# A change to a kernel

A Trainium2 kernel in raw Bass. Each change is traced through the code before it is run; then its result is given, and at the end why.

## The inputs

From the reference program:

~~~python
D_MODEL = 1024
BATCH = 1
SEQ = 256
DEPTH = 1
RET_HEADS = 4
RET_QK_DIM = 128
RET_V_DIM = 256
RET_CHUNK = 128
RET_QK_W = RET_HEADS * RET_QK_DIM
RET_V_W = RET_HEADS * RET_V_DIM
NA_HEADS = 8
NA_HEAD_DIM = 64
NA_W = NA_HEADS * NA_HEAD_DIM
GRID_W = 64
NA_WIN_ROWS = 8
NA_WIN_COLS = 16
NA_Q_BLOCK_COLS = 16
NA_K_BLOCK_COLS = 32
NA_REL_ROWS = 2 * NA_WIN_ROWS - 1
NA_REL_COLS = 2 * NA_WIN_COLS - 1
D_FF = 2816
RMS_EPS = 1e-6
ROPE_BASE = 10000.0
NEG_INF = -1e30
MIX_SPLITS = (RET_QK_W, RET_QK_W, RET_V_W, RET_V_W, NA_W, NA_W, NA_W, D_MODEL, D_MODEL)
MIX_IN_W = sum(MIX_SPLITS)
DEPTH_2 = 2
N_MIXERS = 2
N_MOBA_LAYERS = (DEPTH_2 + 1) // 2
N_DIFF_LAYERS = DEPTH_2 // 2
MOBA_HEAD_DIM = 64
MOBA_HEADS = D_MODEL // MOBA_HEAD_DIM
MOBA_BLOCK = 256
MOBA_TOPK = 3
MOBA_Q_CHUNK = 16
DIFF_HEAD_DIM = 64
DIFF_HEADS = D_MODEL // (2 * DIFF_HEAD_DIM)
DIFF_Q_BLOCK = 128
D_FF_2 = 4 * D_MODEL
ROPE_THETA = 500000.0
MOBA_ROT = MOBA_HEAD_DIM // 4
LN_EPS = 1e-5
def setup_inputs(seed=0):
    out = dict(first_inputs(seed))
    for name, value in second_inputs(seed + 1).items():
        if name != "x":
            out[name + "_2"] = value
    return out
def setup_inputs(seed=0):
    import zlib
    import numpy as np
    out = dict(_drawn_inputs(seed))
    spreads = {}
    factors = {'na_rel_bias': 8.0,
     'ffn2_post_norm': 3.357,
     'diff_lam_q1_2': 5.783,
     'diff_lam_k1_2': 4.168,
     'diff_lam_k2_2': 3.695,
     'diff_subln_g_2': 8.0}
    for name, (base, spread) in spreads.items():
        noise = np.random.default_rng([zlib.crc32(name.encode()), seed]).standard_normal(out[name].shape)
        drawn = base * np.exp(spread * noise) if base else spread * noise
        out[name] = __import__('jax').numpy.asarray(drawn.astype(out[name].dtype))
    for name, factor in factors.items():
        out[name] = (out[name] * factor).astype(out[name].dtype)
    return out
~~~

## The kernel

This version passes the check below. Parts that the changes do not touch are left out, as marked.

~~~python
from contextlib import ExitStack
import math
import numpy as np
import concourse.bass as bass
from concourse import mybir
ALU = mybir.AluOpType
ACT = mybir.ActivationFunctionType
AX = mybir.AxisListType
F32 = mybir.dt.float32
F32R = mybir.dt.float32r
U32 = mybir.dt.uint32
I32 = mybir.dt.int32
P = 128
SEQ = 256
NT = SEQ // P
D = 1024
KD = D // P
BANK = 512
# ... lines 19 to 27 left out
UNIT = 2048
RING = 6
AHEAD = 4
LEAD = 3
RET_H, RET_DK, RET_DV = 4, 128, 256
NA_H, NA_D = 8, 64
# ... lines 34 to 50 left out
U_FFN1 = 0
U_MIX = U_FFN1 + 3 * N_FF
# ... lines 53 to 73 left out
def quarter_bank(b, t, h):
    if b >= 1 and b - 1 in BY_UNIT:
        return 2 * t + h
    return (6, 7, 0, 1)[2 * t + h]
def first_chunk(c):
    return (quarter_bank(0, 0, 0), 5)[c // 2] * BANK + c % 2 * P
def quarter(b, t, h):
    return 4 * b + 2 * t + h + 1
def entry_quarter(b, t, h):
    return quarter(b, t, h) if b else 2 * h + t + 1
def by_pairs(b, t, h):
    return h == 0 and (1 <= b and t == 0 or b > S_MOBA)
def pair_no(b, t):
    return b if b <= S_MOBA else 2 * b + t - S_MOBA - 1
# ... lines 88 to 94 stand in the diff
MOBA_SLOTS = ATTENTION + [(10, ["H3", "O3"], ["S4"]), (11, ["S5"], ["W4", "S6"]), (12, ["O4", "W5", "S7"], ["O5", "W6"]),
                          (13, ["O6", "W7"], ["O7"]), (14, [], [])]
DIFF_SLOTS = ATTENTION + [(10, ["H3", "O3"], ["S4"]), (11, ["S5", "T0", "T1"], ["W4", "S6"]),
                          (12, ["O4", "W5", "S7"], ["O5", "W6"]), (13, ["O7"], ["T3"]), (14, [], [])]
# ... lines 99 to 108 left out
def ring_slot(u):
    return u % RING
def landed(u):
    return 32 * (u // RING + 1)
class Steps:
    def __init__(self, sem):
        self.sem, self.n = sem, 0
    def inc(self, ins):
        ins.then_inc(self.sem, 1)
        self.n += 1
    def wait(self, eng):
        eng.wait_ge(self.sem, self.n)
def two_blocks_kernel(nc, d, out):
    with ExitStack() as ctx:
        def sb(name, shape, dt=F32):
            return ctx.enter_context(nc.sbuf_tensor(name, shape, dt))
        def sem(name):
            return ctx.enter_context(nc.semaphore(name))
# ... lines 127 to 129 left out
        w_raw = sb("w_raw", [P, RING, UNIT])
        lo_w = at("lo_w", [P, RING, UNIT], w_base)
        hi_w = sb("hi_w", [P, RING, UNIT], F32R)
        x = sb("x", [P, NT, D])
        xT_both = sb("xT", [P, KD, 2, SEQ], F32R)
        xT_hi, xT_lo = xT_both[:, :, 0, :], xT_both[:, :, 1, :]
# ... lines 136 to 144 left out
        ident = sb("ident", [P, P])
# ... lines 146 to 150 left out
        vec_cols = sb("vec_cols", [P, 96])
# ... lines 152 to 178 left out
        ps = ctx.enter_context(nc.psum_tensor("ps", [P, 8 * BANK], F32))
        def bank(b, n=1):
            return ps[:, b * BANK:(b + n) * BANK]
        def part(off, n, t=None):
# ... lines 183 to 214 left out
        vec_rows, later_rows, adab_rows = area[0:32, 0:P], area[0:64, 4608:4608 + P], area[0:96, 4608 + P:4608 + 2 * P]
# ... lines 216 to 227 left out
        ada_mlp = part(4096, 2 * UNIT)
# ... lines 229 to 232 left out
        w_hi, w_lo, w_used = sem("w_hi"), sem("w_lo"), sem("w_used")
# ... lines 234 to 241 left out
        xT_done, xT_out, xT_lo_done = sem("xT_done"), sem("xT_out"), sem("xT_lo_done")
# ... lines 243 to 253 left out
        piece_done, mod_sums = sem("piece_done"), sem("mod_sums")
        vec_step, pool_step = sem("vec_step"), sem("pool_step")
        ld_ident, ld_x = sem("ld_ident"), [sem("ld_x0"), sem("ld_x1")]
# ... lines 257 to 262 stand in the diff
        exponent_done, decay_done = sem("exponent_done"), sem("decay_done")
        ret_s, ret_p, ret_y, ret_sq, ret_out = (sem("ret_" + n) for n in ("scores", "probs", "sums", "squares", "out"))
        gate_rg, gated, half_merged, merged = sem("gate_rg"), sem("gated"), sem("half_merged"), sem("merged")
# ... lines 266 to 275 left out
        block = ctx.enter_context(nc.Block())
        def wait_part(eng, s, t, n):
            if (t, n) == (1, 1):
                eng.wait_ge(w_used, LAST_UNIT[s] + 1)
            elif (t, n) == (1, 0) and s in BY_UNIT:
                eng.wait_ge(w_used, LAST_UNIT[s])
            else:
                eng.wait_ge(part_done, PARTS_BEFORE[s] + 2 * t + n + 1)
        def out_part(s, t, n):
            return bank(OUT_BANK[s] + 2 * t + n)
        def tile(t):
            return slice(t * P, (t + 1) * P)
        def half_cols(h):
            return slice(h * BANK, (h + 1) * BANK)
        @block.sync
        def _(sp):
            def slot_free(u):
                if u >= RING:
                    sp.wait_ge(w_used, u + 1 - RING)
            def unit(u, src, k):
                slot_free(u)
                dst = w_raw[:, ring_slot(u), :].rearrange("p (k n) -> p k n", k=k)
                sp.dma_start(dst, src).then_inc(w_landed[ring_slot(u)], 32)
            def swiglu_in(u, w, i, half):
                slot_free(u)
                dst = w_raw[:, ring_slot(u), :].rearrange("p (k g f) -> p k g f", k=4, g=2)
                for g in range(2):
                    src = w[:, 4 * half:4 * half + 4, g, i * FF_B:(i + 1) * FF_B]
                    sp.dma_start(dst[:, :, g, :], src).then_inc(w_landed[ring_slot(u)], 16)
            def swiglu(u0, w_in, w_out):
                w_in = w_in.rearrange("(k p) (g f) -> p k g f", p=P, g=2)
                w_out = w_out.rearrange("(b k p) n -> p b k n", p=P, k=2)
                def out_unit(u, i):
# ... lines 309 to 311 left out
                    sp.dma_start(dst, src).then_inc(w_landed[ring_slot(u)], 32)
# ... lines 313 to 367 left out
            sp.dma_start(ident[:, :], d["ident"]).then_inc(ld_ident, 16)
# ... lines 369 to 402 left out
        def _(pe):
            def low_ready(u):
                pe.wait_ge(w_lo, u + 1)
# ... lines 406 to 409 left out
            def in_unit(u, lhs, c0, banks, first, last, ch=None, part=False, tiles=range(NT), middle=None):
                low_ready(u)
                rhi = hi_w[:, ring_slot(u), :].rearrange("p (k n) -> p k n", k=4)
                rlo = lo_w[:, ring_slot(u), :].rearrange("p (k n) -> p k n", k=4)
                for t in tiles:
                    for k in range(4):
# ... lines 416 to 420 left out
                        mm = three(bank(banks[t]), lhs[0][:, c, tile(t)], lhs[1][:, c, tile(t)], rhi[:, k, :],
                                   rlo[:, k, :], first and k == 0, last and k == 3)
                    if t == NT - 1:
                        mm.then_inc(w_used, 1)
                    elif part:
                        mm.then_inc(part_done, 1)
            def down_part(u, h, c0, t, n, first, last):
                rhi = hi_w[:, ring_slot(u), :].rearrange("p (k n) -> p k n", k=2)
                rlo = lo_w[:, ring_slot(u), :].rearrange("p (k n) -> p k n", k=2)
                for k in range(2):
                    mm = three(bank(2 * t + n), h[0][:, h[2] + c0 + k, tile(t)], h[1][:, h[2] + c0 + k, tile(t)],
                               rhi[:, k, half_cols(n)], rlo[:, k, half_cols(n)], first and k == 0, last and k == 1)
                return mm
            def down_unit(u, h, c0, first):
                low_ready(u)
                for t in range(NT):
                    for n in range(2):
                        mm = down_part(u, h, c0, t, n, first, False)
                mm.then_inc(w_used, 1)
            def down_tail(s, units, last_T, src, lo_done=hidT_lo):
                (u, h, c0, b), rest = units[0], units[1:]
                low_ready(u)
# ... lines 443 to 450 left out
                for (u, h, c0, b), n in order:
                    low_ready(u)
                    pe.wait_ge(lo_done, b + 1)
                    mm = down_part(u, h, c0, 0, n, False, u == units[-1][0])
                    if u == units[-1][0]:
                        mm.then_inc(part_done, 1)
                for u, h, c0, b in units:
                    mm = down_part(u, h, c0, 1, 0, False, u == units[-1][0])
                mm.then_inc(part_done, 1)
                for i, (u, h, c0, b) in enumerate(units):
                    down_part(u, h, c0, 1, 1, False, u == units[-1][0]).then_inc(w_used, 1)
# ... lines 462 to 465 left out
            def x_quarter_T(b, t, h, src):
                if b == 0:
                    pe.wait_ge(ld_x[t], 16)
                elif b - 1 in RMS_STAGES:
                    pe.wait_ge(x_quarter, quarter(b - 1, t, h))
                else:
                    pe.wait_ge(z_quarter, quarter(b - 1 - S_MOBA, t, h))
                for c in range(4):
                    off = first_chunk(c) if (b, t, h) == (0, 0, 0) else quarter_bank(b, t, h) * BANK + c * P
# ... lines 475 to 496 stand in the diff
                        pe.wait_ge(xT_lo_done, entry_quarter(b, t, half))
                    mm = three(bank(4 + 2 * block + t), xT_hi[:, 4 * half + k, tile(t)], xT_lo[:, 4 * half + k, tile(t)],
# ... lines 499 to 504 stand in the diff
                    x_quarter_T(b, 1, 1, src)
                first_three = [(u0, 0, 0), (u0 + 1, 0, 1), (u0 + 2, 1, 0)]
                for u, block, half in first_three:
                    entry_unit(u, b, 0, block, half, second_tile_T if src is zt and block == 1 else None)
                    if src is x and half == 1:
                        second_tile_T()
                for u, block, half in first_three:
                    entry_unit(u, b, 1, block, half)
            def transposes(src, col0, n, off0):
                for c in range(n):
                    for t in range(NT):
                        off = off0 + c * SEQ + t * P
                        mm = pe.transpose(ps[:, off:off + P], src[:, t, col0 + c * P:col0 + (c + 1) * P], ident[:, :])
                return mm
# ... lines 519 to 527 left out
            def quadrant_sums(first, n, b):
                pe.wait_ge(piece_done, first + n)
                pe.matmul(ps[:, b * BANK:b * BANK + 16 * n], quad[:, :], piece_sums[:, 16 * first:16 * (first + n)],
                          start=True, stop=True).then_inc(mod_sums, 1)
            def later_vectors_T():
                pe.wait_ge(ld_vec2, VEC_LOADS_2)
                off = 2 * BANK
                pe.transpose(ps[:, off:off + 64], later_rows[0:64, 0:P], ident[0:64, 0:64])
                pe.transpose(ps[:, off + P:off + P + 96], adab_rows[:, :], ident[0:96, 0:96]).then_inc(vecT, 1)
            xT = (xT_hi, xT_lo)
# ... lines 538 to 566 left out
            def mlp(s, u0, b0, t0):
                def up_turned(j):
# ... lines 569 to 573 left out
                    low_ready(u)
                    whi = hi_w[:, ring_slot(u), :].rearrange("p (k f) -> p k f", k=KD)
                    wlo = lo_w[:, ring_slot(u), :].rearrange("p (k f) -> p k f", k=KD)
                    for f in range(2):
                        dst, cols = bank(pair + f), slice(f * P, (f + 1) * P)
                        for k in range(KD):
                            both = xT_both[:, k, :, :].rearrange("p s n -> p (s n)")
                            if k > 0:
                                pe.matmul(dst[:, 0:SEQ], wlo[:, k, cols], xT_hi[:, k, :], start=False, stop=False)
                            mm = pe.matmul(dst, whi[:, k, cols], both, start=k == 0, stop=k == KD - 1)
                            if k == 0:
                                pe.matmul(dst[:, 0:SEQ], wlo[:, k, cols], xT_hi[:, k, :], start=False, stop=False)
                    mm.then_inc(w_used, 1)
# ... lines 587 to 611 left out
                pair = 4 + 2 * (b % 2)
                in_unit(u0 + 2 * b + half, xT, 4 * half, [pair, pair + 1], half == 0, half == 1, tiles=tiles)
            def idle_products(n):
                for _ in range(n):
# ... lines 616 to 633 stand in the diff
                pe.wait_ge(headT_out, 3)
                if h >= 2:
                    pe.wait_ge(ret_p, h - 1)
                for m in range(NT):
                    off = (h % 2) * BANK + m * SEQ
                    mm = pe.matmul(ps[:, off:off + SEQ], kT[:, h, m * P:(m + 1) * P], qT[:, h, :],
                                   start=True, stop=True)
                mm.then_inc(ret_s, 1)
            def ret_outputs(h):
# ... lines 643 to 647 left out
                for t in range(NT):
                    for m in range(NT):
                        off = (2 + h % 2) * BANK + t * RET_DV
                        mm = pe.matmul(ps[:, off:off + RET_DV],
                                       ret_probs[h % 2][:, m * SEQ + t * P:m * SEQ + (t + 1) * P],
                                       v_nat[:, m, h * RET_DV:(h + 1) * RET_DV], start=m == 0, stop=m == NT - 1)
                mm.then_inc(ret_y, 1)
            def na_scores_of(pair):
# ... lines 656 to 659 left out
                for e in range(2):
                    row = slice(NA_D * e, NA_D * e + NA_D)
                    for t in range(NT):
                        off = e * BANK + t * SEQ
                        mm = pe.matmul(ps[:, off:off + SEQ], nqT[row, pair, t * P:(t + 1) * P], nkT[row, pair, :],
                                       start=True, stop=True)
                mm.then_inc(at_s, 2)
            def na_weights_T(h):
# ... lines 668 to 671 left out
                for m in range(NT):
                    for t in range(NT):
                        off = 2 * BANK + m * SEQ + t * P
                        src = na_probs[h % 2][:, t * SEQ + m * P:t * SEQ + (m + 1) * P]
                        mm = pe.transpose(ps[:, off:off + P], src, ident[:, :])
                mm.then_inc(at_t, 1)
            def na_outputs_of(pair):
# ... lines 679 to 681 left out
                for m in range(NT):
                    for e in range(2):
                        h = 2 * pair + e
                        mm = pe.matmul(ps[NA_D * e:NA_D * e + NA_D, 3 * BANK:3 * BANK + SEQ], nv[:, m, h * NA_D:(h + 1) * NA_D],
                                       na_probsT[e][:, m * SEQ:(m + 1) * SEQ], start=m == 0, stop=m == NT - 1)
                mm.then_inc(at_o, 2)
# ... lines 688 to 721 left out
            pe.wait_ge(ch_lo, CH_RET + KD)
# ... lines 723 to 741 left out
            def attention(s, u0, pb, hb, ab, ch_o, diff):
# ... lines 743 to 749 left out
                def scores(c):
# ... lines 751 to 753 left out
                    for e in range(2):
# ... lines 755 to 757 left out
                        mm = pe.matmul(ps[:, e * BANK + P:e * BANK + 3 * P], q2T[half][row, j, P:SEQ],
                                       k2T[half][row, j, :], start=True, stop=True)
                    mm.then_inc(at_s, 1)
# ... lines 761 to 765 left out
                def weights_T(c):
# ... lines 767 to 774 left out
                    for j in range(n):
                        off = 2 * BANK + j * P
                        mm = pe.transpose(ps[:, off:off + P], src[:, j * P:(j + 1) * P], ident[:, :])
                    mm.then_inc(at_t, 1)
                def outputs(c):
# ... lines 780 to 783 left out
                    if not diff:
# ... lines 785 to 789 left out
                        for e in range(2):
                            mm = pe.matmul(ps[mine[e], off + P:off + SEQ], v2[:, 1, v_of[e]],
# ... lines 792 to 814 left out
                def last_quarter(n, t, c):
                    u = u0 + 14 + n
                    rhi = hi_w[:, ring_slot(u), :].rearrange("p (k n) -> p k n", k=4)
                    rlo = lo_w[:, ring_slot(u), :].rearrange("p (k n) -> p k n", k=4)
                    for k in range(c, c + 2):
                        if t == 0:
                            pe.wait_ge(ch_lo, ch_o + 4 + k + 1)
                        mm = three(bank(4 + n + 2 * t), xT_hi[:, 4 + k, tile(t)], xT_lo[:, 4 + k, tile(t)],
# ... lines 823 to 871 left out
        def _(act):
# ... lines 873 to 877 left out
            def split_hi_half(u, h):
                cols = slice(h * UNIT // 2, (h + 1) * UNIT // 2)
# ... lines 880 to 889 left out
            def quarter_out(b, t, h, scale, offset=None):
                n = entry_quarter(b, t, h)
                act.wait_ge(xT_done, n)
                if n > 2:
                    act.wait_ge(xT_lo_done, n - 2)
                for c in range(4):
                    k = 4 * h + c
                    src = bank(quarter_bank(b, t, h))[:, c * P:(c + 1) * P]
                    dst = quarter_f32[quarter_buffer(b, t, h)][:, c * P:(c + 1) * P]
                    if offset is None:
                        ins = act.activation(dst, src, ACT.Copy, scale=scale[:, k:k + 1])
                    else:
                        ins = act.activation(dst, src, ACT.Identity, scale=scale[:, k:k + 1], bias=offset[:, k:k + 1])
                    if by_pairs(b, t, h) and c == 1:
                        ins.then_inc(xT_pair, 1)
                ins.then_inc(xT_out, 1)
# ... lines 906 to 953 left out
            def swiglu(u0, b0, n, between=None):
                def activation(b, i):
                    act.wait_ge(w_used, u0 + 2 if i == 0 else u0 + 3 * i + 1 + (i == N_FF - 1) * -1)
                    if i >= 1:
                        act.wait_ge(hid_done, b)
                    for t in range(NT):
                        pair = 4 + 2 * (i % 2)
                        ins = act.activation(act_s[:, t, 0:FF_B], ps[:, (pair + t) * BANK:(pair + t) * BANK + FF_B],
                                             ACT.Silu, scale=rstd_x[:, t:t + 1])
                    ins.then_inc(act_done, 1)
                def hidden_hi(b, i):
                    act.wait_ge(hidT, b + 1)
                    off = (4 + 2 * (i % 2)) * BANK
                    hi, _, c0 = ffn_hT[i % 3]
                    act.activation(hi[:, c0:c0 + 2, :], ps[:, off:off + 2 * SEQ].rearrange("p (c n) -> p c n", c=2),
                                   ACT.Copy).then_inc(hidT_hi, 1)
# ... lines 970 to 994 left out
            def mlp(u0, b0, t0):
                def activation(b, i):
                    act.wait_ge(w_used, u0 + 2 if i == 0 else u0 + 4 * i)
                    if i >= 1:
                        act.wait_ge(hid_done, b)
                    pair = 4 + 2 * (i % 2)
                    act.activation(act_s, bank(pair, 2).rearrange("p (t n) -> p t n", t=NT), ACT.Relu)\
                       .then_inc(act_done, 1)
                def hidden_hi(b, i):
                    act.wait_ge(hidT, b + 1)
                    pair = 4 + 2 * (i % 2)
                    hi, _, c0 = mlp_hT[i % 2]
                    act.activation(hi[:, c0:c0 + 4, :], bank(pair, 2).rearrange("p (c n) -> p c n", c=4),
                                   ACT.Copy).then_inc(hidT_hi, 1)
                def low_part(j):
                    act.wait_ge(w_used, u0 + turned_up(j) + 1)
                    if j >= 1:
                        act.wait_ge(up_sum, t0 + j)
                    pair = bank(4 + 2 * (j % 2), 2).rearrange("p (f s n) -> p f s n", f=2, s=2)
                    act.activation(turned_lo, pair[:, :, 1, :], ACT.Copy).then_inc(up_low, 1)
                def turned_hi(j):
                    act.wait_ge(up_sq, t0 + j + 1)
                    hi, _, c0 = turned_hT[j % 4]
                    act.activation(hi[:, c0:c0 + 2, :], turned_sq, ACT.Copy).then_inc(turned_hi_done, 1)
# ... lines 1019 to 1027 left out
                for j in range(N_TURN - 1):
                    low_part(j)
# ... lines 1030 to 1033 left out
                low_part(N_TURN - 1)
                split_hi(u0 + 31)
                turned_hi(N_TURN - 1)
                split_hi(u0 + 32)
# ... lines 1038 to 1047 stand in the diff
            act.wait_ge(vec_out, 1)
            act.wait_ge(xT_done, 1)
            for c in (2, 3):
# ... lines 1051 to 1070 stand in the diff
            def mix_out(b):
                name, j = MIX_BLOCKS[b]
                act.wait_ge(w_used, U_MIX + 2 * b + 2)
                if b == 0:
# ... lines 1075 to 1083 left out
                func = {"rg": ACT.Silu, "gr": ACT.Sigmoid, "gn": ACT.Sigmoid}.get(name, ACT.Copy)
                col = slice(j * BANK, (j + 1) * BANK)
                for t in range(NT):
                    dst = {"rq": stage[0][:, t, :], "rk": stage[1][:, t, :], "nq": stage[0][:, t, :],
                           "nk": stage[1][:, t, :], "rv": v_nat[:, t, col], "nv": nv[:, t, :],
                           "rg": silu_rg[j][:, t, :], "gr": g_ret[:, t, col], "gn": g_na[:, t, col]}[name]
                    ins = act.activation(dst, bank(4 + 2 * (b % 2) + t), func, scale=rstd_x[:, t:t + 1])
                ins.then_inc(proj_out, 1)
            u = U_MIX
            for slot in range(2 * N_MIX):
                if slot % 2 == 0 and slot >= 2:
                    mix_out(slot // 2 - 1)
                if 0 <= slot - 17 < NA_H:
# ... lines 1097 to 1100 left out
                    act.activation(na_probsT[h % 2], bank(2), ACT.Copy).then_inc(at_p, 1)
# ... lines 1102 to 1126 left out
                if 0 <= slot - 19 < NA_H and slot % 2 == 1:
                    pair = (slot - 19) // 2
                    act.wait_ge(at_o, 2 * pair + 2)
                    act.activation(hT_hi[:, pair, :], ps[:, 3 * BANK:3 * BANK + SEQ], ACT.Copy).then_inc(ch_act, 1)
# ... lines 1131 to 1143 left out
            def attention(u0, pb, hb, ab, ch_o, diff):
                def project_out(b):
                    name, j = QKV_BLOCKS[b]
                    n = 2 * j + (name == "k")
                    act.wait_ge(w_used, u0 + 2 * b + 2)
# ... lines 1149 to 1154 left out
                def weights_out(c):
# ... lines 1156 to 1159 left out
                    act.activation(dst[:, 0:n], ps[:, 2 * BANK:2 * BANK + n], ACT.Copy).then_inc(at_p, 1)
# ... lines 1161 to 1181 left out
                def modulation_rows(n):
                    act.wait_ge(mod_T, n + 1)
                    rows, off = (32, 3 * BANK + SEQ) if n else (64, 3 * BANK)
                    act.activation(mod_rows[0:rows, :], ps[0:rows, off:off + P], ACT.Copy).then_inc(mod_row, 1)
# ... lines 1186 to 1196 left out
                def last_heads_out():
                    act.wait_ge(headT, hb + 4)
                    act.wait_ge(headT_out, hb + 3)
                    act.activation(k2T[1], bank(0, 2).rearrange("p (c n) -> p c n", c=4), ACT.Copy).then_inc(headT_out, 1)
# ... lines 1201 to 1280 left out
        def _(vec):
            steps = Steps(vec_step)
# ... lines 1283 to 1291 left out
            def split_lo_half(u, h):
                cols = slice(h * UNIT // 2, (h + 1) * UNIT // 2)
                vec.wait_ge(w_hi, u + 1)
                ins = vec.tensor_tensor(lo_w[:, ring_slot(u), cols], w_raw[:, ring_slot(u), cols],
# ... lines 1296 to 1301 left out
            def chunk_los(first, n, off, hi, lo, dst0, scale=None):
                for k in range(n):
# ... lines 1304 to 1306 left out
                    if scale is None:
                        ins = vec.tensor_tensor(lo[:, dst0 + k, :], src, h, ALU.subtract)
                    else:
                        ins = vec.scalar_tensor_tensor(out=lo[:, dst0 + k, :], in0=src, scalar=scale[:, k:k + 1],
                                                       in1=h, op0=ALU.mult, op1=ALU.subtract)
                    ins.then_inc(ch_lo, 1)
            def quarter_split(b, t, h):
                src = quarter_f32[quarter_buffer(b, t, h)].rearrange("p (c n) -> p c n", c=4)
                hi, lo = xT_hi[:, 4 * h:4 * h + 4, tile(t)], xT_lo[:, 4 * h:4 * h + 4, tile(t)]
                if by_pairs(b, t, h):
                    vec.wait_ge(xT_pair, pair_no(b, t))
                    then(vec.tensor_copy(hi[:, 0:2, :], src[:, 0:2, :]))
                    vec.tensor_tensor(lo[:, 0:2, :], src[:, 0:2, :], hi[:, 0:2, :].bitcast(F32), ALU.subtract)\
                       .then_inc(xT_lo_pair, 1)
                    hi, lo, src = hi[:, 2:4, :], lo[:, 2:4, :], src[:, 2:4, :]
                vec.wait_ge(xT_out, entry_quarter(b, t, h))
                then(vec.tensor_copy(hi, src))
                vec.tensor_tensor(lo, src, hi.bitcast(F32), ALU.subtract).then_inc(xT_lo_done, 1)
# ... lines 1325 to 1358 left out
            def rms_finish(s, t):
                first, v = newton[:, 0, 3:4], newton[:, 1, 3:4]
# ... lines 1361 to 1465 left out
            def hidden_lo(b, i, chunks, h):
                hi, lo, c0 = h
# ... lines 1468 to 1471 left out
            def piece_half(p, half, buf):
                vec.wait_ge(mod_landed[half], 16 * p + 16)
                acc = piece_acc[:, 0, :]
                for k in range(4):
# ... lines 1476 to 1481 left out
                    else:
                        vec.wait_ge(mod_step, KD * p + c)
                        ins = vec.scalar_tensor_tensor(out=acc, in0=row, scalar=c_act[:, c:c + 1], in1=acc,
                                                       op0=ALU.mult, op1=ALU.add)
                    ins.then_inc(mod_step, 1)
            def piece_fold(p):
                vec.wait_ge(mod_step, KD * p + KD)
# ... lines 1489 to 1491 left out
            def mod_columns(n, b, c0, cols):
                vec.wait_ge(mod_sums, n)
                for g in range(4):
                    rows = slice(32 * g, 32 * g + 32)
                    src = ps[rows, b * BANK:b * BANK + 4 * cols].rearrange("p (c g) -> p c g", g=4)[:, :, g]
                    ins = vec.tensor_tensor(mod_cols[rows, c0:c0 + cols], src, adab_cols[rows, c0:c0 + cols], ALU.add)
                then(ins)
            def swiglu(u0, b0, first, p0, n_pieces, between=None, sums=None):
                def product(b, i):
# ... lines 1501 to 1503 left out
                    for t in range(NT):
                        off = (4 + 2 * (i % 2) + t) * BANK + FF_B
                        ins = vec.scalar_tensor_tensor(out=hid[:, t, 0:FF_B], in0=ps[:, off:off + FF_B],
# ... lines 1507 to 1546 left out
            def mlp(u0, b0, t0, s_before, p0=None):
# ... lines 1548 to 1559 left out
                def turned_low(j):
                    hi, lo, c0 = turned_hT[j % 4]
# ... lines 1562 to 1611 left out
            def mod_affine(j):
                layer, g = (0, 3) if j == 1 else (1, 3 * (j - 2))
                mods = mod_cols[:, :].rearrange("p (l g k) -> p l g k", l=2, g=6)
                ln_g = vec_cols[:, C_LNG:C_LNG + 4 * KD].rearrange("p (j k) -> p j k", k=KD)
                ln_b = vec_cols[:, C_LNB:C_LNB + 4 * KD].rearrange("p (j k) -> p j k", k=KD)
                vec.tensor_tensor(aff_a[:, j, :], ln_g[:, j - 1, :], mods[:, layer, g + 1, :], ALU.mult)
# ... lines 1618 to 1624 stand in the diff
                vec.wait_ge(ld_const, CONST_LOADS)
                then(vec.tensor_scalar(dk[:, 5, :], decay[:, :], -1.0, None, ALU.mult))
                vec.tensor_tensor(dk[:, 0, :], decay[:, :], dk[:, 5, :], ALU.max).then_inc(small_in, 1)
                for i in range(2):
# ... lines 1629 to 1645 left out
                then(vec.tensor_tensor(lam[:, 0:1], lam[:, 3:4], lam[:, 2:3], ALU.subtract))
                then(vec.tensor_scalar(lam[:, 0:1], lam[:, 0:1], -LAMBDA_INIT, None, ALU.add))
                then(vec.tensor_scalar(subln[:, :], subln[:, :], 1.0 - LAMBDA_INIT, None, ALU.mult))
            vec.memset(piece_acc[:, 0, :], 0.0).then_inc(still_zero, 1)
# ... lines 1650 to 1685 stand in the diff
                split_lo(u)
            vec.wait_ge(c_done, 1)
            swiglu(U_FFN1, B_FFN1, 1, 0, PIECES[0], small_vectors)
            after_rms(S_FFN1, U_MIX, row_ffn, 0.5)
            vec.wait_ge(ld_tab, 16 * 3)
            for slot in range(2 * N_MIX):
                if 0 <= slot - 15 < NA_H:
# ... lines 1693 to 1702 left out
                    then(vec.scalar_tensor_tensor(out=na_scores, in0=bank(h % 2), scalar=-NA_D ** -0.5,
                                                  in1=bias[h % 2].rearrange("p t n -> p (t n)"),
                                                  op0=ALU.mult, op1=ALU.subtract))
# ... lines 1706 to 1717 left out
                if slot in (2, 4):
# ... lines 1719 to 1722 left out
                    for t in range(NT):
# ... lines 1724 to 1731 left out
                        vec.tensor_tensor(a, tm[0], tm[1], ALU.subtract)
                        ins = vec.tensor_tensor(b, tm[2], tm[3], ALU.add)
# ... lines 1734 to 1765 left out
                if slot in (16, 18):
# ... lines 1767 to 1769 left out
                    col = slice(j * BANK, (j + 1) * BANK)
                    vec.tensor_tensor(y_nat[:, :, col], y_nat[:, :, col], silu_rg[j], ALU.mult).then_inc(gated, 1)
                if 0 <= slot - 19 < NA_H and slot % 2 == 1:
                    pair = (slot - 19) // 2
                    vec.wait_ge(ch_act, CH_NA + pair + 1)
                    vec.tensor_tensor(hT_lo[:, pair, :], ps[:, 3 * BANK:3 * BANK + SEQ], hT_hi[:, pair, :].bitcast(F32),
                                      ALU.subtract).then_inc(ch_lo, 1)
# ... lines 1777 to 1780 left out
            cols = [slice(0, BANK), slice(BANK, 2 * BANK)]
            chunk_los(CH_RET, KD, lambda k: k * SEQ, xT_hi, xT_lo, 0)
            split_lo(u + AHEAD)
            for n in range(2):
                vec.wait_ge(w_used, u + n + 1)
# ... lines 1786 to 1790 left out
            def merge(n):
                vec.wait_ge(w_used, u + 4 + 2 * n)
# ... lines 1793 to 1807 left out
            def attention(u0, pb, hb, ab, ch_o, diff):
# ... lines 1809 to 1824 left out
                def heads_out(n):
                    vec.wait_ge(headT, hb + n + 1)
                    dst = [q2T[0], k2T[0], q2T[1], k2T[1]][n]
                    vec.tensor_copy(dst, bank(0, 2).rearrange("p (c n) -> p c n", c=4)).then_inc(headT_out, 1)
# ... lines 1829 to 1843 left out
                def combine(c):
                    vec.wait_ge(at_e, ab + c + 1)
                    vec.wait_ge(at_t, ab + c)
                    first, second = total[:, c % 4, 0:NT], total[:, c % 4, NT:2 * NT]
# ... lines 1848 to 1852 left out
                    for t, cols in enumerate([slice(0, P), slice(P, 3 * P)]):
                        ins = vec.scalar_tensor_tensor(out=probs_w[:, cols], in0=probs[c % 2][:, 3 * P:6 * P][:, cols],
# ... lines 1855 to 1857 left out
                def shares(c):
# ... lines 1859 to 1863 left out
                    for t, cols in enumerate([slice(0, P), slice(P, 3 * P)]):
                        n = (t + 1) * P
                        ins = vec.tensor_tensor(both[:, :, cols], both[:, :, cols],
# ... lines 1867 to 1898 left out
                def outputs(c):
# ... lines 1900 to 1906 left out
                    else:
                        vec.wait_ge(ch_act, ch_o + c + 1)
                        hi, lo = (hT_hi, hT_lo) if c < 4 else (xT_hi, xT_lo)
# ... lines 1910 to 2003 left out
            def vector(dst, src):
                pool.dma_start(dst, src).then_inc(ld_vec2, 16)
# ... lines 2006 to 2095 left out
    tables = {"ident": np.eye(P, dtype=np.float32), "quad": np.tile(np.eye(32, dtype=np.float32), (4, 4))}
# ... lines 2097 to 2127 left out
~~~

## The check

Each version is built for the chip and then run in the instruction-level simulator with its race detector on. The run must end, and the outputs must be finite and agree with the reference within bounds. A version can fail by a data race, a semaphore race, a deadlock, NaN or inf, wrong values, a read of memory that it has not written, or a refusal by the build. The simulator fills memory that was never written with NaN and refuses most reads of bytes that still belong to an earlier tile. The race detector takes semaphore waits and drains, with what follows from them, as order. Queue order serves between TensorE's matmuls and transposes, except in the row-tile case below; on another engine it does not order a compute instruction's write after an earlier compute instruction's read, whatever the distance. It also counts as data races, when nothing orders them, two engines on one PSUM bank and 32-partition quadrant, reads included; two matmuls from different row tiles of one tiling mode into one bank and quadrant; and two Pool instructions in which different Q7 cores both read or both write the same 16 partitions, the cores being counted from each operand's start partition. A wait on an engine's compute instruction covers its earlier compute instructions. Most reads of SBUF or PSUM bytes last written under another tensor's name are refused, padding included.

## Change 1, to the kernel above

~~~diff
--- before.py
+++ after.py
@@ -88,7 +88,7 @@
 def quarter_buffer(b, t, h):
     return h if b else t
 C_F1, C_MIX, C_F2, C_C, C_LNG, C_LNB = 0, 8, 16, 24, 32, 64
-VEC_LOADS, VEC_LOADS_2, CONST_LOADS = 16 * 4, 16 * 3, 16 * 9
+VEC_LOADS, VEC_LOADS_2, CONST_LOADS = 16 * 3, 16 * 3, 16 * 9
 ATTENTION = [(0, [], []), (1, [], []), (2, [], []), (3, [], ["H0"]), (4, [], ["H1"]), (5, [], ["S0"]),
              (6, [], ["S1", "W0"]), (7, [], ["S2", "O0", "W1"]), (8, [], ["S3", "O1", "W2"]),
              (9, ["H2"], ["O2", "W3"])]
@@ -257,6 +257,7 @@
         table_zero, still_zero = sem("table_zero"), sem("still_zero")
         first_landed, first_hi, first_lo = sem("first_landed"), sem("first_hi"), sem("first_lo")
         first_x, first_x_hi = sem("first_x"), sem("first_x_hi")
+        ld_gain = sem("ld_gain")
         ld_vec, ld_vec2, ld_const, ld_row, ld_tab = sem("ld_vec"), sem("ld_vec2"), sem("ld_const"), sem("ld_row"), sem("ld_tab")
         vecT, vec_out, c_done = sem("vecT"), sem("vec_out"), sem("c_done")
         small_exp, small_in = sem("small_exp"), sem("small_in")
@@ -475,22 +476,14 @@
                     mm = pe.transpose(ps[:, off:off + P], src[:, t, (4 * h + c) * P:(4 * h + c + 1) * P], ident[:, :])
                 mm.then_inc(xT_done, 1)
             def entry_unit(u, b, t, block, half, between=None):
-                if u <= 1:
-                    pe.wait_ge(first_lo, u + 1)
-                else:
-                    low_ready(u)
+                low_ready(u)
                 if by_pairs(b, t, half):
                     pe.wait_ge(xT_lo_pair, pair_no(b, t))
-                elif u == 0 and t == 0:
-                    pe.wait_ge(first_x, 1)
                 else:
                     pe.wait_ge(xT_lo_done, entry_quarter(b, t, half))
                 rhi = hi_w[:, ring_slot(u), :].rearrange("p (k n) -> p k n", k=4)
                 rlo = lo_w[:, ring_slot(u), :].rearrange("p (k n) -> p k n", k=4)
                 for k in range(4):
-                    if u <= 1 and k == 2:
-                        low_ready(u)
-                        pe.wait_ge(xT_lo_done, entry_quarter(b, t, half))
                     if k == 2 and between is not None:
                         between()
                     if by_pairs(b, t, half) and k == 2:
@@ -499,6 +492,31 @@
                                rhi[:, k, :], rlo[:, k, :], half == 0 and k == 0, half == 1 and k == 3)
                 if t == NT - 1:
                     mm.then_inc(w_used, 1)
+            def opening_unit(u):
+                rhi = hi_w[:, ring_slot(u), :].rearrange("p (k n) -> p k n", k=4)
+                rlo = lo_w[:, ring_slot(u), :].rearrange("p (k n) -> p k n", k=4)
+                for t in range(NT):
+                    if (u, t) == (0, 0):
+                        pe.wait_ge(first_x, 1)
+                    else:
+                        pe.wait_ge(xT_lo_done, entry_quarter(0, t, u))
+                    for k in range(4):
+                        if t == 0 and k < 2:
+                            pe.wait_ge(first_hi, 2 * u + k + 1)
+                        if t == 0 and k == 2:
+                            pe.wait_ge(w_hi, u + 1)
+                            pe.wait_ge(xT_lo_done, entry_quarter(0, 0, u))
+                        c = 4 * u + k
+                        pe.matmul(bank(4 + t), xT_hi[:, c, tile(t)], rhi[:, k, :], start=c == 0, stop=False)
+                        pe.matmul(bank(4 + t), xT_lo[:, c, tile(t)], rhi[:, k, :], start=False, stop=False)
+                pe.wait_ge(first_lo, u + 1)
+                for t in range(NT):
+                    for k in range(4):
+                        if t == 0 and k == 2:
+                            low_ready(u)
+                        c = 4 * u + k
+                        mm = pe.matmul(bank(4 + t), xT_hi[:, c, tile(t)], rlo[:, k, :], start=False, stop=c == KD - 1)
+                mm.then_inc(w_used, 1)
             def entry(u0, b, src):
                 def second_tile_T():
                     x_quarter_T(b, 1, 0, src)
@@ -616,18 +634,21 @@
                     pe.matmul(ps[:, 3 * BANK:3 * BANK + SEQ], piece_acc[:, 0, 0:P], piece_acc[:, 0, SEQ:2 * SEQ],
                               start=True, stop=True)
             pe.wait_ge(still_zero, 1)
-            idle_products(6)
+            idle_products(4)
             pe.wait_ge(ld_ident, 16)
-            pe.wait_ge(ld_vec, VEC_LOADS)
-            pe.transpose(ps[:, 2 * BANK:2 * BANK + 32], vec_rows[0:32, :], ident[0:32, 0:32]).then_inc(vecT, 1)
+            pe.wait_ge(ld_gain, 16)
+            pe.transpose(ps[:, 2 * BANK:2 * BANK + KD], vec_rows[0:KD, :], ident[0:KD, 0:KD]).then_inc(vecT, 1)
             x_quarter_T(0, 0, 0, x)
             x_quarter_T(0, 1, 0, x)
             x_quarter_T(0, 0, 1, x)
             x_quarter_T(0, 1, 1, x)
-            idle_products(4)
-            for u, block, half in [(U_FFN1, 0, 0), (U_FFN1 + 1, 0, 1), (U_FFN1 + 2, 1, 0)]:
-                for t in range(NT):
-                    entry_unit(u, 0, t, block, half)
+            idle_products(1)
+            pe.wait_ge(ld_vec, VEC_LOADS)
+            pe.transpose(ps[:, 3 * BANK:3 * BANK + 32], vec_rows[0:32, :], ident[0:32, 0:32]).then_inc(vecT, 1)
+            for u in range(2):
+                opening_unit(u)
+            for t in range(NT):
+                entry_unit(U_FFN1 + 2, 0, t, 1, 0)
             swiglu(S_FFN1, U_FFN1, B_FFN1, None)
             entry(U_MIX, S_MIX, x)
             def ret_scores(h):
@@ -1038,10 +1059,11 @@
                 if u0 == U_MLP1:
                     split_hi(u0 + 33)
                     split_hi(u0 + 34)
-            def vector(dst, src):
-                act.dma_start(dst, src).then_inc(ld_vec, 16)
+            def vector(dst, src, landed_sem):
+                act.dma_start(dst, src).then_inc(landed_sem, 16)
             for col, name in ((C_F1, "ffn1_pre_norm"), (C_MIX, "mix_pre_norm"), (C_F2, "ffn2_pre_norm"), (C_C, "c_2")):
-                vector(vec_rows[col:col + KD, :], d[name].rearrange("o (k p) -> (o k) p", p=P))
+                vector(vec_rows[col:col + KD, :], d[name].rearrange("o (k p) -> (o k) p", p=P),
+                       ld_gain if col == C_F1 else ld_vec)
             act.wait_ge(table_zero, 2)
             act.activation(table_in[:, 1:2], table_in[:, 0:1], ACT.Copy)
             f1 = vec_cols[:, C_F1:C_F1 + KD]
@@ -1051,20 +1073,24 @@
                 src = ps[:, first_chunk(c):first_chunk(c) + P]
                 act.activation(xT_hi[:, c, tile(0)], src, ACT.Copy, scale=f1[:, c:c + 1]).then_inc(first_x_hi, 1)
             act.wait_ge(first_landed, 32)
-            act.activation(hi_w[:, 0, 0:UNIT // 2], w_raw[:, 0, 0:UNIT // 2], ACT.Copy).then_inc(first_hi, 1)
+            for k in range(2):
+                cols = slice(k * BANK, (k + 1) * BANK)
+                act.activation(hi_w[:, 0, cols], w_raw[:, 0, cols], ACT.Copy).then_inc(first_hi, 1)
             act.wait_ge(w_landed[0], 32)
             act.activation(hi_w[:, 0, UNIT // 2:UNIT], w_raw[:, 0, UNIT // 2:UNIT], ACT.Copy).then_inc(w_hi, 1)
-            quarter_out(0, 1, 0, f1)
             quarter_out(0, 0, 1, f1)
+            quarter_out(0, 1, 1, f1)
             act.wait_ge(w_landed[ring_slot(1)], landed(1))
-            act.activation(hi_w[:, 1, 0:UNIT // 2], w_raw[:, 1, 0:UNIT // 2], ACT.Copy).then_inc(first_hi, 1)
+            for k in range(2):
+                cols = slice(k * BANK, (k + 1) * BANK)
+                act.activation(hi_w[:, 1, cols], w_raw[:, 1, cols], ACT.Copy).then_inc(first_hi, 1)
             act.activation(hi_w[:, 1, UNIT // 2:UNIT], w_raw[:, 1, UNIT // 2:UNIT], ACT.Copy).then_inc(w_hi, 1)
-            quarter_out(0, 1, 1, f1)
             split_hi(2)
             for t in range(NT):
                 x_squares(-1, t)
             for u in range(3, AHEAD):
                 split_hi(u)
+            act.wait_ge(vec_out, 2)
             act.activation(c_act[:, :], vec_cols[:, C_C:C_C + KD], ACT.Silu).then_inc(c_done, 1)
             swiglu(U_FFN1, B_FFN1, 1, small_vectors)
             after_rms(S_FFN1, U_MIX, vec_cols[:, C_MIX:C_MIX + KD])
@@ -1618,7 +1644,7 @@
                 then(vec.tensor_tensor(aff_b[:, j, :], ln_b[:, j - 1, :], mods[:, layer, g + 1, :], ALU.mult))
                 return vec.tensor_tensor(aff_b[:, j, :], aff_b[:, j, :], mods[:, layer, g, :], ALU.add)
             def later_vectors():
-                vec.wait_ge(vecT, 2)
+                vec.wait_ge(vecT, 3)
                 vec.tensor_copy(vec_cols[:, C_LNG:C_LNG + 64], ps[:, 2 * BANK:2 * BANK + 64])
                 vec.tensor_copy(adab_cols[:, :], ps[:, 2 * BANK + P:2 * BANK + P + 96]).then_inc(vec_out, 1)
             def small_vectors():
@@ -1650,36 +1676,49 @@
             vec.memset(table_in[:, :], 0.0).then_inc(table_zero, 1)
             vec.memset(ln_eps[:, :], LN_EPS).then_inc(table_zero, 1)
             vec.wait_ge(vecT, 1)
-            vec.tensor_copy(vec_cols[:, 0:32], ps[:, 2 * BANK:2 * BANK + 32]).then_inc(vec_out, 1)
+            vec.tensor_copy(vec_cols[:, 0:KD], ps[:, 2 * BANK:2 * BANK + KD]).then_inc(vec_out, 1)
+            f1 = vec_cols[:, C_F1:C_F1 + KD]
             hi, lo = xT_hi[:, :, tile(0)], xT_lo[:, :, tile(0)]
             first = [ps[:, first_chunk(c):first_chunk(c) + P] for c in range(4)]
-            def first_low_part(c):
-                return vec.scalar_tensor_tensor(out=lo[:, c, :], in0=first[c], scalar=vec_cols[:, C_F1 + c:C_F1 + c + 1],
-                                                in1=hi[:, c, :].bitcast(F32), op0=ALU.mult, op1=ALU.subtract)
+            def low_part(dst, src, c, high):
+                return vec.scalar_tensor_tensor(out=dst, in0=src, scalar=f1[:, c:c + 1], in1=high.bitcast(F32),
+                                                op0=ALU.mult, op1=ALU.subtract)
             def low_half(u, h):
                 cols = slice(h * UNIT // 2, (h + 1) * UNIT // 2)
                 return vec.tensor_tensor(lo_w[:, u, cols], w_raw[:, u, cols], hi_w[:, u, cols].bitcast(F32), ALU.subtract)
             vec.wait_ge(xT_done, 1)
             vec.wait_ge(vec_out, 1)
             for c in range(2):
-                steps.inc(vec.tensor_scalar(hi[:, c, :], first[c], vec_cols[:, C_F1 + c:C_F1 + c + 1], None, ALU.mult))
+                steps.inc(vec.tensor_scalar(hi[:, c, :], first[c], f1[:, c:c + 1], None, ALU.mult))
             steps.wait(vec)
-            first_low_part(0)
-            first_low_part(1).then_inc(first_x, 1)
+            low_part(lo[:, 0, :], first[0], 0, hi[:, 0, :])
+            low_part(lo[:, 1, :], first[1], 1, hi[:, 1, :]).then_inc(first_x, 1)
             vec.wait_ge(first_x_hi, 2)
-            first_low_part(2).then_inc(xT_out, 1)
-            first_low_part(3).then_inc(xT_lo_done, 1)
-            vec.wait_ge(first_hi, 1)
+            low_part(lo[:, 2, :], first[2], 2, hi[:, 2, :]).then_inc(xT_out, 1)
+            low_part(lo[:, 3, :], first[3], 3, hi[:, 3, :]).then_inc(xT_lo_done, 1)
+            vec.wait_ge(xT_done, 2)
+            hi, lo = xT_hi[:, :, tile(1)], xT_lo[:, :, tile(1)]
+            second = [bank(quarter_bank(0, 1, 0))[:, c * P:(c + 1) * P] for c in range(4)]
+            for c in range(4):
+                steps.inc(vec.tensor_scalar(hi[:, c, :], second[c], f1[:, c:c + 1], None, ALU.mult))
+            steps.wait(vec)
+            for c in range(4):
+                ins = low_part(lo[:, c, :], second[c], c, hi[:, c, :])
+                if c == 2:
+                    ins.then_inc(xT_out, 1)
+            ins.then_inc(xT_lo_done, 1)
+            vec.wait_ge(first_hi, 2)
             low_half(0, 0).then_inc(first_lo, 1)
             vec.wait_ge(w_hi, 1)
             low_half(0, 1).then_inc(w_lo, 1)
-            quarter_split(0, 1, 0)
             quarter_split(0, 0, 1)
-            vec.wait_ge(first_hi, 2)
+            quarter_split(0, 1, 1)
+            vec.wait_ge(first_hi, 4)
             low_half(1, 0).then_inc(first_lo, 1)
             vec.wait_ge(w_hi, 2)
             low_half(1, 1).then_inc(w_lo, 1)
-            quarter_split(0, 1, 1)
+            vec.wait_ge(vecT, 2)
+            vec.tensor_copy(vec_cols[:, KD:32], ps[:, 3 * BANK + KD:3 * BANK + 32]).then_inc(vec_out, 1)
             split_lo(2)
             x_factor(1)
             for u in range(3, AHEAD):
~~~

### Trace

1. The hunks, in order.
   - `VEC_LOADS` goes from 64 to 48.
   - A new semaphore `ld_gain` is added.
   - `entry_unit` loses its `u <= 1` and `u == 0` cases.
   - `opening_unit(u)` is new: banks 4 and 5, `first_x`, `first_hi`, `w_hi`, `xT_lo_done`, `first_lo`, `w_lo`, `w_used`.
   - PE prologue: idle products go 6/4 to 4/1. The gain transpose of 8 rows goes to bank 2, and a 32-row transpose to bank 3. `vecT` now has one more increment.
   - ACT: the gain load goes on `ld_gain`. `first_hi` counts four pieces. `quarter_out(0,1,0)` is gone, `quarter_out(0,1,1)` moves up, and a `vec_out` 2 wait precedes `c_act`.
   - DVE: `later_vectors` waits `vecT` 3. The first copy takes 8 columns, and quarter (0,1,0) is split directly out of bank 0. The splits are reordered, and columns 8 to 31 are copied from bank 3.

2. Vector loads. `C_F1` = 0 goes to `ld_gain` (16) and the three others to `ld_vec`, 48 = `VEC_LOADS`. PE waits `ld_gain` 16 before reading `vec_rows[0:8]`; the loads still in flight write rows 8 to 31, which are other partitions. The second transpose reads rows 0:32 after both waits. Shapes: [8,128] with `ident[0:8, 0:8]` gives [128,8], and [32,128] gives [128,32]. Both are in bounds.

3. Columns of `vec_cols`. DVE copies 0:8 from bank 2, `vec_out` 1. ACT's early scales are `f1[:, c]` and `scale[:, k:k+1]` with k at most 7, inside 0:8. Columns 8:32 come from `ps[:, 3 * BANK + KD:3 * BANK + 32]`, matching the transpose's columns. `c_act` reads 24:32 behind `vec_out` 2, and `C_MIX` is read later on ACT.

4. Does bank 3 collide? Idle products write it before the transpose on PE, and MATMULs complete in program order. DVE reads only after `vecT` 2. The next PE writes after the transpose are banks 4 and 5, then 6 and 7 in unit 2. Unit 2 begins with `low_ready(2)`, `w_lo` 3, which DVE reaches in `split_lo(2)` after its bank-3 copy. Later down products to bank 3 are therefore ordered behind the copy.

5. Counts of `first_hi`. ACT increments 1, 2 for unit 0 and 3, 4 for unit 1. PE waits `2 * u + k + 1`: 1, 2, then 3, 4. Each piece is 512 columns, exactly one k of `rhi`. DVE waits 2 before `low_half(0, 0)` and 4 before `low_half(1, 0)`, each covering both pieces. For k = 2 PE waits `w_hi` u+1. One engine makes all of these increments.

6. Activations read by `opening_unit(0)`. At t=0, `first_x` 1 covers chunks 0 and 1, hi and lo, all DVE writes. k=2 waits `xT_lo_done` 1. Chunks 2 and 3 of hi are ACT writes, ordered through `first_x_hi` 2 and DVE's wait on it. At t=1, `entry_quarter(0,1,0)` = 2. For u=1 the values are 3 and 4. The inner wait of the t=0, k=2 step for u=1 repeats 3.

7. Bank 5 held chunks 2 and 3 of the first quarter (`first_chunk`: banks 6 and 5). Could PE overwrite them early? The first write to bank 5 follows `xT_lo_done` 2, and DVE's bank-5 reads precede its increment 1; ACT's reads precede those. Bank 4 has no earlier reader in the printed prologue.

8. Accumulation. `start=c == 0` appears once per bank, at u=0, k=0. Everything else has start False, and the last `rlo` product at c=7 stops. Each bank receives hi·hi, lo·hi and hi·lo for c = 0 to 7, the three products. The low-weight products wait `first_lo` u+1, and at k=2 `low_ready(u)`; the t=1 pass comes after both. Only the order of sums changes. `w_used` is incremented once per unit on the last matmul, as the ring expects.

9. Quarter (0,1,0) on DVE. `quarter_bank(0,1,0)` = 0, written before `xT_done` 2, which DVE waits for. Four `tensor_scalar` steps write hi, then `steps.wait(vec)` orders the same-engine reads. Each `scalar_tensor_tensor` has one PSUM input and one SBUF input, which is legal. No ACT access to bank 0 remains here; (0,0,1) is bank 7 and (0,1,1) is bank 1.

10. `xT_out` mixes engines. DVE's two increments sit on the third low part of each quarter; ACT's come from `quarter_out(0,0,1)` and `(0,1,1)`. Could DVE's wait for 3 be met without ACT's first? ACT is sequential, so its second cannot stand in for its first. Could it be met without DVE's second? That needs both of ACT's, and the last has n=4, waiting `xT_lo_done` 2, which follows DVE's increment at c == 2. So the set for 3 is fixed, and the wait for 4 needs all.

11. `quarter_f32` buffers. (0,0,1) uses 0 and (0,1,1) uses 1, each first used now. For b=1, h=0 is n=5, waiting `xT_lo_done` 3, after the split that read buffer 0. n=6 waits 4, covering buffer 1.

12. Deadlock? PE issues all four quarter transposes before any wait on DVE or ACT work. ACT's waits are `xT_done` 3 and 4, `xT_lo_done` 1 and 2, and landings. DVE reaches `xT_lo_done` 2 needing only `first_x_hi` and `xT_done` 2. Its `vecT` 2 wait needs PE past `ld_vec` 48, which depends on DMAs only. ACT's `vec_out` 2 follows. No cycle appears.

13. Unit 2 in `entry_unit`: banks 6 and 7, `low_ready(2)`. Bank 7 was read by ACT in `quarter_out(0,0,1)`; DVE's `xT_out` 3 wait precedes `w_lo` 3, so that read is ordered. Bank 6's DVE reads precede too. `by_pairs(0, t, 0)` is false, so the plain `xT_lo_done` wait holds.

14. Removed idle products read `piece_acc`. The remaining ones all precede `vecT` 2 on PE, and DVE accumulates into `piece_acc` only after that wait.

15. `vecT` and `vec_out` run to 3. `later_vectors` moves to 3, matching `later_vectors_T`. Any other waiters on these counts, and what else shares `area[0:32, 0:P]` while the later transpose reads it, stand in lines left out. The printed lines show no such conflict.

16. Weighing. No printed access is left unordered. The riskiest new access is PE's product into bank 5 after DVE took over quarter (0,1,0); `pe.wait_ge(xT_lo_done, entry_quarter(0, t, u))` closes it. The mixed `xT_out` count is closed by the increment at `c == 2` ahead of `xT_lo_done`. The residue is unseen overlays of `area` and unseen count waits. The forecast is a pass.

Verdict before the run: it passes the check (chance of passing: 77 in 100).

### Result

The version passed the check. It also gave the right result on a Trainium2 chip.

## Why change 1 passed

A near version failed with a data race:

~~~text
PsumBankConflict: PSUM bank conflict (core 0): PE WRITE(ps) and the earlier DVE READ(ps) both use PSUM bank 2, partitions 0-31, and nothing orders them: the earlier instruction is DVE instruction #4 and engine PE is only synchronized with DVE instructions through #1.
Prior Instruction I-8261 : DVE TensorCopy wait:S[vecT]>=1 out=[dt.float32@vec_cols_set:[[96, 128], [1, 8]]] in=[dt.float32@ps_set+1024:[[4096, 128], [1, 8]]]  update:S[vec_out]++1
[cut]
~~~

From that version to this one:

~~~diff
--- before.py
+++ after.py
@@ -643,8 +643,7 @@
             x_quarter_T(0, 0, 1, x)
             x_quarter_T(0, 1, 1, x)
+            idle_products(1)
             pe.wait_ge(ld_vec, VEC_LOADS)
-            off = 2 * BANK + P
-            pe.transpose(ps[:, off:off + 32], vec_rows[0:32, :], ident[0:32, 0:32]).then_inc(vecT, 1)
-            idle_products(1)
+            pe.transpose(ps[:, 3 * BANK:3 * BANK + 32], vec_rows[0:32, :], ident[0:32, 0:32]).then_inc(vecT, 1)
             for u in range(2):
                 opening_unit(u)
@@ -1696,5 +1695,5 @@
             low_part(lo[:, 1, :], first[1], 1, hi[:, 1, :]).then_inc(first_x, 1)
             vec.wait_ge(first_x_hi, 2)
-            low_part(lo[:, 2, :], first[2], 2, hi[:, 2, :])
+            low_part(lo[:, 2, :], first[2], 2, hi[:, 2, :]).then_inc(xT_out, 1)
             low_part(lo[:, 3, :], first[3], 3, hi[:, 3, :]).then_inc(xT_lo_done, 1)
             vec.wait_ge(xT_done, 2)
@@ -1706,4 +1705,6 @@
             for c in range(4):
                 ins = low_part(lo[:, c, :], second[c], c, hi[:, c, :])
+                if c == 2:
+                    ins.then_inc(xT_out, 1)
             ins.then_inc(xT_lo_done, 1)
             vec.wait_ge(first_hi, 2)
@@ -1718,5 +1719,5 @@
             low_half(1, 1).then_inc(w_lo, 1)
             vec.wait_ge(vecT, 2)
-            vec.tensor_copy(vec_cols[:, KD:32], ps[:, 2 * BANK + P + KD:2 * BANK + P + 32]).then_inc(vec_out, 1)
+            vec.tensor_copy(vec_cols[:, KD:32], ps[:, 3 * BANK + KD:3 * BANK + 32]).then_inc(vec_out, 1)
             split_lo(2)
             x_factor(1)
~~~

The easiest place to break was the split of the vector transpose in two. DVE reads the first result with `vec.tensor_copy(vec_cols[:, 0:KD], ps[:, 2 * BANK:2 * BANK + KD])`. PE issues the second transpose before any DVE wait later than `still_zero`.

The near version put that transpose at `off = 2 * BANK + P`. Its columns were disjoint from those read, but in the same bank and quadrants. The message names PE writing bank 2 against DVE instruction #4, the copy of 8 columns, with PE synchronized only through #1. `ld_gain`, `ld_vec` and the x loads are DMA waits and cover no DVE read.

This version writes `ps[:, 3 * BANK:3 * BANK + 32]` and copies from bank 3. Before it only PE's idle products touch bank 3, and MATMULs complete in program order. DVE's read waits `vecT` 2. PE's later bank-3 writes come after `low_ready(2)`, which DVE meets in `split_lo(2)`, after its copy. PE next touches bank 2 after `first_x`, a later DVE instruction than the 8-column copy. The old kernel had a single early transpose, with no second PE write that soon.

The rule is bank × quadrant, not address: PSUM page of the Trainium skill, the check and the message.

The trace in hindsight. The forecast was right. Step 4 decided it: it orders bank 3 on both sides. It never asks why bank 2 would fail, which is the near version's fault, and step 16 ranks bank 5 as the riskiest instead.

Step 12 is false: "PE issues all four quarter transposes before any wait on DVE or ACT work". `pe.wait_ge(still_zero, 1)` waits on a DVE memset first. Its "needing only `first_x_hi` and `xT_done` 2" is false too: DVE also waits `vecT` 1, `vec_out` 1 and `xT_done` 1. Its list of ACT's waits is short as well: ACT also waits `table_zero` 2, `vec_out` 1 and `xT_done` 1. The absence of a cycle stands, as that memset waits for nothing printed.

Step 15 rested on left-out lines; the pass settles its doubts about `area` and the `vecT` and `vec_out` counts for the check.

To carry over. When one early PE result is split into two, place the second by PSUM bank and quadrant rather than by free columns. Check that PE has waited on the other engine's read of the first before it writes that bank again.
